# A change to a kernel

A Trainium2 kernel in raw Bass. Each change is traced through the code before it is run; then its result is given, and at the end why.

## The inputs

From the reference program:

~~~python
D_MODEL = 1024
BATCH = 1
SEQ = 256
DEPTH = 2
N_A = DEPTH // 2
N_B = DEPTH - N_A
Q_BLOCK = 128
RMS_EPS = 1e-6
FOX_HEADS = 16
FOX_HEAD_DIM = D_MODEL // FOX_HEADS
FOX_WIDTH = FOX_HEADS * FOX_HEAD_DIM
MLA_HEADS = 16
MLA_NOPE = 64
MLA_ROPE = 32
MLA_V = 64
KV_RANK = 4 * MLA_V
Q_RANK = 12 * MLA_V
ROPE_THETA = 10000.0
D_FF = ((8 * D_MODEL // 3 + 255) // 256) * 256
DEPTH_2 = 1
CHUNK = 64
N_MEM = 256
EPS = 1e-6
SB_HEADS = 8
SB_HEAD_DIM = 64
SB_WIDTH = SB_HEADS * SB_HEAD_DIM
SB_Q_BLOCK = 128
GDN_HEADS = 4
GDN_HEAD_DIM = 128
GDN_WIDTH = GDN_HEADS * GDN_HEAD_DIM
CONV_WIDTH = 4
X_HEADS = 4
X_HEAD_DIM = D_MODEL // X_HEADS
PEER_HEADS = 8
PEER_KEYS = 128
PEER_EXPERTS = PEER_KEYS * PEER_KEYS
PEER_TOPK = 16
PEER_QDIM = 256
PEER_TOKEN_BLOCK = 128
IN_SPLIT_SIZES = (SB_WIDTH, SB_WIDTH, SB_WIDTH, GDN_WIDTH, GDN_WIDTH, GDN_WIDTH, GDN_WIDTH,
                  GDN_HEADS, GDN_HEADS, D_MODEL, D_MODEL)
_drawn_inputs = setup_inputs
def setup_inputs(seed=0):
    out = dict(first_inputs(seed))
    for name, value in second_inputs(seed + 1).items():
        if name != "x":
            out[name + "_2"] = value
    return out
def setup_inputs(seed=0):
    import zlib
    import numpy as np
    out = dict(_drawn_inputs(seed))
    spreads = {}
    factors = {'kv_norm': 4.293,
     'ckv_norm': 3.917,
     'cq_norm': 5.163,
     'gdn_norm_g_2': 4.373,
     'g_cross_2': 6.994,
     'g_mem_2': 6.084,
     'g_final_2': 8.03,
     'g_peer_2': 8.0}
    for name, (base, spread) in spreads.items():
        noise = np.random.default_rng([zlib.crc32(name.encode()), seed]).standard_normal(out[name].shape)
        drawn = base * np.exp(spread * noise) if base else spread * noise
        out[name] = __import__('jax').numpy.asarray(drawn.astype(out[name].dtype))
    for name, factor in factors.items():
        out[name] = (out[name] * factor).astype(out[name].dtype)
    return out
~~~

## The kernel

This version passes the check below. Parts that the changes do not touch are left out, as marked.

~~~python
from contextlib import ExitStack, contextmanager
import numpy as np
import concourse.bass as bass
from concourse import mybir
F32, F32R, U32, I32 = mybir.dt.float32, mybir.dt.float32r, mybir.dt.uint32, mybir.dt.int32
ALU, ACT = mybir.AluOpType, mybir.ActivationFunctionType
AX = mybir.AxisListType.X
ds = bass.ds
P = 128
NT = 2
S = NT * P
D = 1024
KC = D // P
DFF = 2816
FB = DFF // P
EPS = 1e-6
# ... lines 17 to 21 left out
TOPK, PH = 16, 8
# ... lines 23 to 36 left out
NCONST = _at
# ... lines 38 to 72 left out
    def add(self, sem, n=1):
        if self.i is None:
            self.base[sem] = self.base.get(sem, 0) + n
        else:
            self.local[sem] = self.local.get(sem, 0) + n
# ... lines 78 to 81 left out
    def next(self, sem, n=1):
        self.add(sem, n)
        return self.due(sem)
# ... lines 85 to 96 left out
def program(nc, a, out, per_iter):
    with ExitStack() as ctx:
# ... lines 99 to 101 left out
        def sem(name):
            if name not in sems:
                sems[name] = ctx.enter_context(nc.semaphore(name))
            return sems[name]
# ... lines 106 to 109 left out
        ps = ctx.enter_context(nc.psum_tensor("ps", [P, 8, 512], F32))
        CT = sb("CT", [P, NCONST])
        SLOT = [sb(f"SLOT{s}", [P, 4096]) for s in range(4)]
        H = sb("H", [P, NT, D])
        XS = sb("XS", [P, NT, D])
        XT = sb("XT", [P, KC, S])
        XT2 = sb("XT2", [P, KC, S])
        V = sb("V", [P, NT, D])
        OT = sb("OT", [P, KC, S])
        ROWG = sb("ROWG", [P, D])
        GCOL = sb("GCOL", [P, P])
        WF = sb("WF", [P, KC, 16])
        SS = sb("SS", [P, 16])
        RS = sb("RS", [P, 16])
# ... lines 124 to 128 left out
        IDENT = const("ident")
        def arena(off, *shape, parts=P):
            n = int(np.prod(shape))
            v = AR[0:parts, off:off + n]
            assert off + n <= 18200, (off, n)
            if len(shape) == 1:
                return v
            names = "abcde"[:len(shape)]
            return v.rearrange(f"p ({' '.join(names)}) -> p {' '.join(names)}", **{m: k for m, k in zip(names, shape)})
        def halves(off, *shape):
            return view(ARH[:, off:off + int(np.prod(shape))], *shape)
        def view(x, *shape):
            names = "abcde"[:len(shape)]
            return x.rearrange(f"p ({' '.join(names)}) -> p {' '.join(names)}", **{m: k for m, k in zip(names, shape)})
# ... lines 143 to 166 left out
        DG = arena(17920, NT, P)
# ... lines 168 to 182 left out
        VN, OI = view(ROWG[:], NT, 512), V[:, :, 0:512]
        GT = (view(XT2[:].rearrange("p a b -> p (a b)"), NT, D), XS)
        MG = arena(4096, NT, D)
        MEM = arena(8192, NT, D)
        ONX = arena(4096, NT, XD)
        QP = arena(0, 2, S)
        SC, SCR = arena(768, NT, 2, P), arena(1280, NT, 2, P)
        TV, TIF = arena(1792, NT, 2, 16), arena(1920, NT, 2, 16)
        CAND, CANDR = arena(1984, NT, 256), arena(2496, NT, 256)
        BV, PAF, PBF = arena(3008, NT, 16), arena(3104, NT, 16), arena(3136, NT, 16)
        OH = arena(3300, NT, 256)
        GX, AX_, NB = arena(4000, NT, TOPK), arena(4032, NT, TOPK), arena(4064, NT)
# ... lines 195 to 205 stand in the diff
        SMALL = sb("SMALL", [P, 128])
        GSM, AEXP, GDNG = SMALL[:, 0:8], SMALL[:, 8:12], SMALL[:, 12:13]
        GZ, GL, GG = (view(SMALL[:, 16 + 8 * n_:24 + 8 * n_], NT, 4) for n_ in range(3))
        RAW, EX = SMALL[:, 40:72], SMALL[:, 72:104]
        PSCR = sb("PSCR", [P, 16])
        ASCR = sb("ASCR", [P, 64])
        POSI = sb("POSI", [P, S], I32)
        full = {r: [sem(f"full_{r}{b}") for b in range(8)] for r in "va"}
        free = {r: [sem(f"free_{r}{b}") for b in range(8)] for r in "va"}
        here = [sem(f"slot_here{s}") for s in range(4)]
# ... lines 216 to 219 left out
        def inner(x, n):
            shape = list(x.shape)
            names = "abc"[:len(shape) - 1]
            lhs = " ".join(names[:-1]) + f" ({names[-1]} o)"
            return x.rearrange(f"p {lhs} -> p {' '.join(names)} o", o=1).to_broadcast(shape + [n])
# ... lines 225 to 228 left out
        def u_row(j):
            return PAIR[j][:, 0:D]
        def v_row(j):
            return PAIR[j][:, D:2 * D]
        g_at = dict(attn0=0, attn1=8, ffn0=16, ffn1=24, kv=32, ckv=40, cq=42, mix=48, cross=56, mem=64, peer=72, conv=80)
        def gcol(name, k, n):
            o = g_at[name] + k
            return GCOL[:, o:o + n]
# ... lines 237 to 254 left out
        def _(sp):
# ... lines 256 to 261 left out
            def slot(s, *shape):
                return view(SLOT[s][:, 0:int(np.prod(shape))], *shape)
            def row_gain(src):
                sp.wait_ge(sem("rowg_used"), T.due(sem("rowg_used")))
                sp.dma_start(ROWG[:], src.to_broadcast([P, D])).then_inc(sem("rowg_here"), 16)
                T.add(sem("rowg_used"))
# ... lines 268 to 283 left out
            sp.dma_start(IDENT, a["consts"][:, 0:P]).then_inc(sem("ident_here"), 16)
            sp.dma_start(H[:], x_in).then_inc(sem("x_here"), 16)
            for name, src in GAINS:
                r0 = g_at[name]
                sp.dma_start(SLOT[0][r0:r0 + src.shape[0], 0:P], src).then_inc(here[0], 16)
# ... lines 289 to 292 left out
            sp.dma_start(CT[:, P:], a["consts"][:, P:]).then_inc(sem("const_here"), 16)
# ... lines 294 to 349 left out
            for t in range(NT):
                sp.wait_ge(sem("result"), t + 1)
                sp.dma_start(y[:, t, :], H[:, t, :]).then_inc(sem("out_done"), 16)
            sp.wait_ge(sem("out_done"), 16 * NT)
        @block.tensor
        def _(pe):
            T = Tally(pe, "pe", per_iter)
            pending = []
            def first(ins):
                if pending:
                    ins.then_inc(pending.pop(0), 1)
            def take(*banks):
                for b in banks:
                    pe.wait_ge(free["v"][b], T.due(free["v"][b]))
                    pe.wait_ge(free["a"][b], T.due(free["a"][b]))
            evacuated = take
            def release(s):
                pending.append(used[s])
# ... lines 368 to 371 left out
            def group(outp, pairs):
                pairs = list(pairs)
                for n_, (l, r) in enumerate(pairs):
                    m = pe.matmul(outp, l, r, start=(n_ == 0), stop=(n_ == len(pairs) - 1))
                    if n_ < len(pairs) - 1:
                        first(m)
                return m
            def tr(outp, src):
                return pe.transpose(outp, src, IDENT)
            def slot(s, *shape):
                return view(SLOT[s][:, 0:int(np.prod(shape))], *shape)
# ... lines 383 to 392 left out
            def turned(src, n_chunks, banks=(0, 1, 2, 3)):
                pe.wait_ge(sem("xs_ready"), T.next(sem("xs_ready")))
# ... lines 395 to 404 left out
            def norm_t():
                turned(H, KC)
                evacuated(0, 1, 2, 3)
            def cols(X, t, k):
                return X[:, k, t * P:(t + 1) * P]
# ... lines 410 to 427 left out
            def out_end(ready, bank):
                evacuated(bank)
                for t in range(NT):
                    for k in range(ready, KC):
                        m = pe.matmul(ps[:, 6 + t, :], cols(OT, t, k), slot(2, KC, 512)[:, k, :], start=False, stop=(k == KC - 1))
                    m.then_inc(full["v"][6 + t], 1)
                    T.add(free["v"][6 + t])
                release(2)
                row_tile(3, (2, 3), OT)
# ... lines 437 to 733 left out
            for n_, s_ in ((1, 2), (2, 3)):
                pe.wait_ge(here[s_], T.next(here[s_], 16))
# ... lines 736 to 738 left out
            pe.wait_ge(here[0], T.next(here[0], 16))
# ... lines 740 to 746 left out
            def gate_part(n_, b, ks=range(KC)):
                c, t = n_ // 2, n_ % 2
                s_ = 3 - c % 2
                if ks[0] == 0:
                    if t == 0:
                        pe.wait_ge(here[s_], T.next(here[s_], 16))
# ... lines 753 to 831 left out
            def up_part(n_, ks):
                c, t = n_ // 2, n_ % 2
                if n_ == 0 and ks[0] == 0:
                    pe.wait_ge(here[0], T.next(here[0], 16))
# ... lines 836 to 862 left out
            pe.wait_ge(here[1], T.next(here[1], 16))
            for c in range(2):
                for t in range(NT):
                    b = 4 + 2 * c + t
                    take(b)
                    group(ps[:, b, :], ((cols(OT, t, 4 + k), slot(1, 4, D)[:, k, c * 512:(c + 1) * 512]) for k in range(4))).then_inc(full["v"][b], 1)
# ... lines 869 to 879 left out
            def cross_proj():
                for s_, X in ((0, XT), (1, XT2)):
                    pe.wait_ge(here[s_], T.next(here[s_], 16))
# ... lines 883 to 896 left out
            def cross_attend(i, turn_before=True):
# ... lines 898 to 910 left out
                for t in range(NT):
                    m = group(ps[:, 4, t * XD:(t + 1) * XD], ((PT[:, 0, (2 * t + k) * P:(2 * t + k + 1) * P], V[:, k, ds(i * XD, XD)]) for k in range(2)))
                m.then_inc(full["v"][4], 1)
                T.add(free["v"][4])
            def cross_turn():
                evacuated(4)
# ... lines 917 to 923 left out
            evacuated(4, 5, 6, 7)
            flush()
            assert not pending
# ... lines 927 to 929 left out
            assert not pending
            with T.loop("cross", 2) as i:
                cross_scores()
                cross_proj()
                cross_attend(i + 1)
                assert not pending
            cross_scores()
            evacuated(5)
# ... lines 938 to 945 stand in the diff
                take(4 + q)
                group(ps[:, 4 + q, 0:S], ((PW[:, q, k, :], XT[:, k, :]) for k in range(KC))).then_inc(full["a"][4 + q], 1)
                T.add(free["a"][4 + q])
            def match():
                release(0)
                pe.wait_ge(here[1], T.next(here[1], 16))
                evacuated(4, 5)
                take(7)
                for n_ in range(4):
                    t, q = n_ // 2, n_ % 2
                    m = pe.matmul(ps[:, 7, n_ * P:(n_ + 1) * P], QP[:, q, t * P:(t + 1) * P], SUBK[:, q, :], start=True, stop=True)
                    if n_ < 3:
                        first(m)
                m.then_inc(full["v"][7], 1)
                T.add(free["v"][7])
                release(1)
            def mix_v(t, g):
                for j in range(4 * g, 4 * g + 4):
                    pe.wait_ge(sem("diag_ready"), T.next(sem("diag_ready")))
                    for c in range(2):
                        m = pe.matmul(ps[:, 2 * t + c, :], DIAG[:, j, :], v_row(j)[:, c * 512:(c + 1) * 512], start=False, stop=False)
# ... lines 967 to 975 stand in the diff
            assert not pending
            with T.loop("peer", PH - 1) as i:
                query(0)
                mix_v(0, 0)
                query(1)
                mix_v(0, 1)
                match()
# ... lines 983 to 986 left out
                assert not pending
            for t in range(NT):
                for g in range(4):
                    mix_v(t, g)
                for b in (2 * t, 2 * t + 1):
                    pe.matmul(ps[:, b, 0:1], const("zero"), XT[:, 0, 0:1], start=False, stop=True).then_inc(full["v"][b], 1)
                    T.add(free["v"][b])
        @block.scalar
        def _(act):
# ... lines 996 to 998 left out
            def signal(name):
                spare.append(len(spare) % 64)
                act.copy(ASCR[:, spare[-1]:spare[-1] + 1], CT[:, 0:1]).then_inc(sem(name) if isinstance(name, str) else name, 1)
            def root(n=NT):
                act.wait_ge(sem("rms_ready"), T.next(sem("rms_ready")))
                act.activation(RS[:, 0:n], RS[:, 0:n], ACT.Sqrt).then_inc(sem("rstd_ready"), 1)
# ... lines 1005 to 1016 left out
            def turned_probs():
                for hh in range(2):
                    act.wait_ge(full["a"][3 + hh], T.next(full["a"][3 + hh]))
                    act.copy(PT[:, hh, 0:384], ps[:, 3 + hh, 0:384]).then_inc(free["a"][3 + hh], 1)
            def ot_copy(i, b=2):
                act.wait_ge(full["a"][b], T.next(full["a"][b]))
                act.copy(OT[:, ds(i, 1), :].rearrange("p o s -> p (o s)"), ps[:, b, 0:S]).then_inc(free["a"][b], 1)
            def qk_copy(scale):
                act.wait_ge(full["a"][0], T.next(full["a"][0]))
                act.mul(QT[:, 0, :], ps[:, 0, 0:S], scale)
                act.copy(KT[:, 0, :], ps[:, 0, S:2 * S]).then_inc(free["a"][0], 1)
            def high_gu(b):
                act.wait_ge(raw_here[b], T.next(raw_here[b], 32))
                act.copy(WGU[:, b, 0].rearrange("p g k n -> p (g k n)"), SLOT[b][:, 0:2 * KC * P]).then_inc(sem("high_ready"), 1)
            def high_dn(b):
                act.wait_ge(raw_here[2 + b], T.next(raw_here[2 + b], 16))
                act.wait_ge(sem(f"dn_used{b}"), T.due(sem(f"dn_used{b}")))
                act.copy(WDN[:, b, 0, :], SLOT[2 + b][:, 0:D]).then_inc(sem("high_ready"), 1)
# ... lines 1035 to 1038 left out
            def ffn(l):
# ... lines 1040 to 1042 left out
                for g in range(4):
                    act.wait_ge(sem("xt_ready"), T.next(sem("xt_ready")))
                    act.copy(XH[:, 0, 2 * g:2 * g + 2, :], XT[:, 2 * g:2 * g + 2, :]).then_inc(sem("high_ready"), 1)
# ... lines 1046 to 1061 left out
            def fox_copy(h):
# ... lines 1063 to 1069 left out
                act.copy(KT[64:P, 1, :], ps[64:P, 6, 0:S]).then_inc(free["a"][6], 1)
# ... lines 1071 to 1092 left out
            act.copy(KRT[0:96, :], ps[0:96, 4, 0:S]).then_inc(free["a"][4], 1)
            for t in range(NT):
                act.wait_ge(full["a"][t], T.next(full["a"][t]))
                act.copy(KVA[:, t, 0:KVR], ps[:, t, 0:KVR]).then_inc(free["a"][t], 1)
# ... lines 1097 to 1099 left out
            for t in range(NT):
                for c in range(2):
                    b = (2, 3, 6, 7)[2 * t + c]
                    act.wait_ge(full["a"][b], T.next(full["a"][b]))
                    act.copy(KVA[:, t, 384 * c:384 * c + 384], ps[:, b, 0:384]).then_inc(free["a"][b], 1)
            signal("kva_ready")
            root()
            def mla_copy():
                act.wait_ge(full["a"][0], T.next(full["a"][0]))
                act.copy(QRAW[0:96, :, :], view(ps[0:96, 0, :], 2, S)).then_inc(free["a"][0], 1)
                act.wait_ge(full["a"][6], T.next(full["a"][6]))
                act.copy(KT[0:64, :, :], view(ps[0:64, 6, :], 2, S)).then_inc(free["a"][6], 1)
# ... lines 1112 to 1156 left out
            for n_, b in enumerate((0, 7, 2, 3, 4, 5)):
                act.wait_ge(full["a"][b], T.next(full["a"][b]))
                act.copy(PRE[:, 2 * n_:2 * n_ + 2, CONV - 1:], view(ps[:, b, :], 2, S)).then_inc(free["a"][b], 1)
# ... lines 1160 to 1166 left out
            for t in range(NT):
                act.wait_ge(full["a"][6 + t], T.next(full["a"][6 + t]))
                act.activation(V[:, t, 512:], ps[:, 6 + t, :], ACT.Silu).then_inc(free["a"][6 + t], 1)
            act.wait_ge(sem("rnorm_ready"), T.next(sem("rnorm_ready")))
            act.activation(SQ[:], SQ[:], ACT.Sqrt).then_inc(sem("sqrt_ready"), 1)
# ... lines 1172 to 1181 left out
            for t in range(NT):
                act.wait_ge(full["a"][4 + t], T.next(full["a"][4 + t]))
                act.copy(AT[:, t, :], ps[:, 4 + t, :]).then_inc(free["a"][4 + t], 1)
            signal("at_ready")
            gate_out(3, 1)
            for t in range(NT):
                act.wait_ge(full["a"][6 + t], T.next(full["a"][6 + t]))
                act.copy(QKT[:, t, :], ps[:, 6 + t, :]).then_inc(free["a"][6 + t], 1)
            for lev in range(1, 6):
                for t in range(NT):
                    act.wait_ge(full["a"][t], T.next(full["a"][t]))
                    act.copy(PP[:, t, :], ps[:, t, :]).then_inc(free["a"][t], 1)
# ... lines 1194 to 1196 left out
            for t in range(NT):
                act.wait_ge(full["a"][2 + t], T.next(full["a"][2 + t]))
                act.copy(WT[:, t, :], ps[:, 2 + t, :]).then_inc(free["a"][2 + t], 1)
            root(8)
            gate_out(7, 2)
            signal("gt_ready")
            root()
            root()
            def cross_copy():
# ... lines 1206 to 1208 left out
                act.copy(KT[:], view(ps[:, 6, :], 2, S)).then_inc(free["a"][6], 1)
            def cross_turned():
                act.wait_ge(full["a"][3], T.next(full["a"][3]))
                act.copy(PT[:, 0, :], ps[:, 3, :]).then_inc(free["a"][3], 1)
            def cross_out(i):
                act.wait_ge(full["a"][5], T.next(full["a"][5]))
                act.copy(OT[:, ds(i * 2, 2), :], view(ps[:, 5, :], 2, S)).then_inc(free["a"][5], 1)
# ... lines 1216 to 1222 left out
                cross_probs()
                cross_copy()
                cross_turned()
                cross_out(i)
            cross_probs()
# ... lines 1228 to 1234 stand in the diff
            def gate_exp(t):
                act.wait_ge(sem("best_ready"), T.next(sem("best_ready")))
                act.activation(GX[:, t, :], BV[:, t, :], ACT.Exp, bias=NB[:, t:t + 1], accum_out=GS[:, t:t + 1]).then_inc(sem("gate_exp"), 1)
            def gelu(t, g):
                act.wait_ge(sem("dots_ready"), T.next(sem("dots_ready")))
                act.activation(AX_[:, t, 4 * g:4 * g + 4], DOT[:, t, 4 * g:4 * g + 4], ACT.Gelu).then_inc(sem("gelu_ready"), 1)
            def diagonals(t, g):
                act.wait_ge(sem("av_ready"), T.next(sem("av_ready")))
                for j in range(4 * g, 4 * g + 4):
                    act.activation(DIAG[:, j, :], IDENT, ACT.Copy, scale=AV[:, t, j:j + 1]).then_inc(sem("diag_ready"), 1)
            def weigh(t, between=None, after=1):
                for g in range(4):
                    gelu(t, g)
# ... lines 1248 to 1256 stand in the diff
                weigh(0, between=lambda: query_copy(1), after=2)
# ... lines 1258 to 1266 stand in the diff
        @block.gpsimd
        def _(pool):
            T = Tally(pool, "pool", per_iter)
            pool.memset(QT[64:P, 0, :], 0.0)
            pool.memset(QT[0:64, 1, :], 0.0)
# ... lines 1272 to 1285 stand in the diff
            chain = sem("dve_chain")
            TT, TS, STT = dve.tensor_tensor, dve.tensor_scalar, dve.scalar_tensor_tensor
            def settled(*banks):
                for b in banks:
                    dve.wait_ge(free["v"][b], T.due(free["v"][b]))
            def rstd(width, n):
                TS(RS[:, 0:n], SS[:, 0:n], 1.0 / width, EPS, ALU.mult, ALU.add).then_inc(chain, 1)
                dve.wait_ge(chain, T.next(chain))
                dve.reciprocal(RS[:, 0:n], RS[:, 0:n]).then_inc(sem("rms_ready"), 1)
                dve.wait_ge(sem("rstd_ready"), T.next(sem("rstd_ready")))
            spare = []
            def signal(name):
                spare.append(34 + len(spare) % 24)
                dve.tensor_copy(SM[:, spare[-1]:spare[-1] + 1], SM[:, 33:34]).then_inc(sem(name), 1)
            def root_mean(src, w, squared=False):
                if squared:
                    m = TT(SS[:, 0:NT], SS[:, 10:10 + NT], SS[:, 10 + NT:10 + 2 * NT], ALU.add)
                else:
                    for t in range(NT):
                        m = STT(XS[:, t, 0:w], src[:, t, 0:w], 1.0, src[:, t, 0:w], ALU.mult, ALU.mult, accum_out=SS[:, t:t + 1])
# ... lines 1306 to 1308 left out
            def scaled(src, w, squared=False):
                root_mean(src, w, squared)
                for t in range(NT):
                    m = TS(DG[:, t, :], IDENT, RS[:, t:t + 1], None, ALU.mult)
                return m
            def gained_rows(dst):
                for t in range(NT):
                    m = STT(dst[:, t, :], H[:, t, :], RS[:, t:t + 1], ROWG[:], ALU.mult, ALU.mult)
                return m
            def gained(X, name, n_chunks, banks=(0, 1, 2, 3), X2=None, name2=None):
                for g in range(n_chunks // 2):
# ... lines 1320 to 1324 left out
                    TT(X[:, 2 * g:2 * g + 2, :], src, inner(gcol(name, 2 * g, 2), S), ALU.mult).then_inc(free["v"][b], 1)
                    T.add(free["v"][b])
            def norm(name, X=None, X2=None, name2=None, src=None, squared=True):
                scaled(H if src is None else src, D, squared).then_inc(sem("xs_ready"), 1)
                gained(XT if X is None else X, name, KC, X2=X2, name2=name2)
            def values(banks_of):
                for c in range(2):
                    for t in range(NT):
                        b = banks_of(c, t)
                        dve.wait_ge(full["v"][b], T.next(full["v"][b]))
                        dve.tensor_copy(V[:, t, c * 512:(c + 1) * 512], ps[:, b, :]).then_inc(free["v"][b], 1)
                        T.add(free["v"][b])
            def residual(banks_of=lambda c, t: 2 * c + t, order=None):
                for c in range(2):
                    for t in range(NT):
                        b = banks_of(c, t)
                        dve.wait_ge(full["v"][b], T.next(full["v"][b]))
                        half = H[:, t, c * 512:(c + 1) * 512]
                        TT(half, half, ps[:, b, :], ALU.add).then_inc(free["v"][b], 1)
                        T.add(free["v"][b])
                        settled(b)
                        m = STT(XS[:, t, c * 512:(c + 1) * 512], half, 1.0, half, ALU.mult, ALU.mult, accum_out=SS[:, 10 + NT * c + t:11 + NT * c + t])
                m.then_inc(chain, 1)
                dve.wait_ge(chain, T.next(chain))
# ... lines 1349 to 1354 left out
            def attend_tail(i):
                for hh in range(2):
                    dve.wait_ge(sem("probs_ready"), T.next(sem("probs_ready")))
                dve.reciprocal(SM[:, 16:24], SM[:, 8:16]).then_inc(chain, 1)
# ... lines 1359 to 1372 left out
            def low_dn(b):
                dve.wait_ge(sem("high_ready"), T.next(sem("high_ready")))
                low(WDN[:, b, 1, :], SLOT[2 + b][:, 0:D], WDN[:, b, 0, :]).then_inc(used[2 + b], 1)
# ... lines 1376 to 1388 left out
            def ffn(l):
                scaled(H, D, squared=True).then_inc(sem("xs_ready"), 1)
                for g in range(4):
                    dve.wait_ge(full["v"][g], T.next(full["v"][g]))
                    TT(XT[:, 2 * g:2 * g + 2, :], view(ps[:, g, :], 2, S), inner(gcol(f"ffn{l}", 2 * g, 2), S), ALU.mult).then_inc(free["v"][g], 1)
# ... lines 1394 to 1419 left out
            scaled(H, D).then_inc(sem("xs_ready"), 1)
# ... lines 1421 to 1432 left out
            STT(LF[:], LF[:], 0.0, LF2[:], ALU.min, ALU.subtract).then_inc(chain, 1)
# ... lines 1434 to 1439 left out
            TS(CUMT[:], ps[0:16, 5, 0:S], -1.0, None, ALU.mult).then_inc(free["v"][5], 1)
# ... lines 1441 to 1444 left out
            def fox_scores(i):
                for hh in range(2):
                    dve.wait_ge(full["v"][1 + hh], T.next(full["v"][1 + hh]))
                    STT(LG[:, hh, 0:P], ps[:, 1 + hh, 0:P], CQ[:, 0, ds(i * 2 + hh, 1)], CAUSAL[:, P:2 * P], ALU.add, ALU.add)
                    STT(LG[:, hh, P:3 * P], ps[:, 1 + hh, P:3 * P], CQ[:, 1, ds(i * 2 + hh, 1)], CAUSAL, ALU.add, ALU.add).then_inc(free["v"][1 + hh], 1)
# ... lines 1450 to 1469 left out
            TS(ang, posf, const("inv_freq", 96), None, ALU.mult).then_inc(chain, 1)
            dve.wait_ge(chain, T.next(chain))
            MAGIC = 12582912.0
            for n_, quarter in ((0, 0.25), (1, 0.0)):
                x, k = ANG[R96, n_, :], posf
                TS(k, ang, 1.0 / TWO_PI, quarter, ALU.mult, ALU.add).then_inc(chain, 1)
                dve.wait_ge(chain, T.next(chain))
                TS(k, k, MAGIC, None, ALU.add).then_inc(chain, 1)
                dve.wait_ge(chain, T.next(chain))
                TS(k, k, MAGIC, None, ALU.subtract).then_inc(chain, 1)
                dve.wait_ge(chain, T.next(chain))
                STT(x, k, -PI_PARTS[0], ang, ALU.mult, ALU.add).then_inc(chain, 1)
                dve.wait_ge(chain, T.next(chain))
                STT(x, k, -PI_PARTS[1], x, ALU.mult, ALU.add).then_inc(chain, 1)
                dve.wait_ge(chain, T.next(chain))
                STT(x, k, -PI_PARTS[2], x, ALU.mult, ALU.add).then_inc(chain, 1)
                dve.wait_ge(chain, T.next(chain))
                TS(x, x, quarter * TWO_PI, 3.1415925, ALU.add, ALU.min).then_inc(chain, 1)
# ... lines 1488 to 1496 left out
            scaled(KVA, KVR).then_inc(sem("xs_ready"), 1)
# ... lines 1498 to 1513 left out
            scaled(KVA, QR).then_inc(sem("xs_ready"), 1)
# ... lines 1515 to 1608 left out
            STT(GG, GZ, -1.0, outer(AEXP, NT), ALU.mult, ALU.mult).then_inc(chain, 1)
            dve.wait_ge(chain, T.next(chain))
            signal("g_ready")
            for n_ in range(4):
                dve.wait_ge(full["v"][4 + n_], T.next(full["v"][4 + n_]))
                TS(SQ[:, 2 * n_:2 * n_ + 2, :], view(ps[:, 4 + n_, :], 2, S), EPS, None, ALU.add).then_inc(free["v"][4 + n_], 1)
                T.add(free["v"][4 + n_])
            settled(4, 5, 6, 7)
            dve.reciprocal(SQ[:], SQ[:]).then_inc(sem("rnorm_ready"), 1)
# ... lines 1618 to 1639 left out
            for t in range(NT):
                dve.wait_ge(full["v"][t], T.next(full["v"][t]))
                TT(view(KBG[:, t, :], GH, P), view(ps[:, t, :], GH, P), inner(BE[:, t, :], P), ALU.mult)
                TT(view(KD[:, t, :], GH, P), view(ps[:, t, :], GH, P), inner(EX[:, 8 + 4 * t:12 + 4 * t], P), ALU.mult).then_inc(free["v"][t], 1)
                T.add(free["v"][t])
            for t in range(NT):
                dve.wait_ge(full["v"][2 + t], T.next(full["v"][2 + t]))
                TT(view(VB[:, t, :], GH, P), view(ps[:, 2 + t, :], GH, P), inner(BT[:, t, :], P), ALU.mult).then_inc(free["v"][2 + t], 1)
                T.add(free["v"][2 + t])
            settled(2, 3)
            for t in range(NT):
                dve.wait_ge(full["v"][4 + t], T.next(full["v"][4 + t]))
                TT(view(AA[:, t, :], GH, P), view(ps[:, 4 + t, :], GH, P), inner(BT[:, t, :], P), ALU.mult).then_inc(chain, 1)
# ... lines 1653 to 1663 left out
            for t in range(NT):
# ... lines 1665 to 1668 left out
                TT(view(UI[:, t, :], GH, P), outer(IDENT, GH), view(UI[:, t, :], GH, P), ALU.subtract).then_inc(chain, 1)
# ... lines 1670 to 1688 left out
            for c in range(4):
# ... lines 1690 to 1696 left out
                TT(view(ST, GH, P), view(ST, GH, P), inner(EX[:, 16 + 4 * c:20 + 4 * c], P), ALU.mult).then_inc(chain, 1)
# ... lines 1698 to 1709 left out
                half = slice(c // 2 * 512, c // 2 * 512 + 512)
                TT(MG[:, c % 2, half], ps[:, c, :], GT[0][:, c % 2, half], ALU.mult).then_inc(free["v"][c], 1)
# ... lines 1712 to 1715 left out
            dve.tensor_reduce(SS[:, 0:8], VN[:].rearrange("p t (h d) -> p (t h) d", h=GH), AX, ALU.add).then_inc(chain, 1)
# ... lines 1717 to 1722 left out
            TT(OI[:], OI[:], V[:, :, 512:], ALU.mult).then_inc(chain, 1)
            dve.wait_ge(chain, T.next(chain))
            signal("og_ready")
            for g in range(2):
                dve.wait_ge(full["v"][g], T.next(full["v"][g]))
                TS(OT[:, 4 + 2 * g:6 + 2 * g, :], view(ps[:, g, :], 2, S), GDNG, None, ALU.mult).then_inc(free["v"][g], 1)
                T.add(free["v"][g])
            dve.wait_ge(sem("gt_ready"), T.next(sem("gt_ready")))
            for c in range(2):
                for t in range(NT):
                    b = 4 + 2 * c + t
                    half = XS[:, t, c * 512:(c + 1) * 512]
                    dve.wait_ge(full["v"][b], T.next(full["v"][b]))
                    TT(half, ps[:, b, :], half, ALU.mult).then_inc(free["v"][b], 1)
                    T.add(free["v"][b])
            settled(*range(8))
            TT(MG[:], MG[:], XS[:], ALU.add).then_inc(chain, 1)
# ... lines 1740 to 1746 left out
            scaled(MEM, D).then_inc(sem("xs_ready"), 1)
            residual()
            gained(XT2, "mem", KC, (4, 5, 6, 7))
            settled(4, 5, 6, 7)
            scaled(H, D, squared=True).then_inc(sem("xs_ready"), 1)
            values(lambda c, t: 4 + 2 * c + t)
            gained(XT, "cross", KC)
            def cross_scores():
# ... lines 1755 to 1757 left out
                settled(1)
                dve.tensor_reduce(SM[:, 0:2], view(LG[:, 0, :], 2, S), AX, ALU.max, negate=True).then_inc(sem("max_ready"), 1)
            def cross_tail():
                dve.wait_ge(sem("probs_ready"), T.next(sem("probs_ready")))
                dve.reciprocal(SM[:, 16:18], SM[:, 8:10]).then_inc(chain, 1)
                dve.wait_ge(chain, T.next(chain))
                dve.wait_ge(full["v"][4], T.next(full["v"][4]))
                for t in range(NT):
                    m = TS(ONX[:, t, :], ps[:, 4, t * XD:(t + 1) * XD], SM[:, 16 + t:17 + t], None, ALU.mult)
                m.then_inc(free["v"][4], 1)
                T.add(free["v"][4])
            with T.loop("cross", 3) as i:
                cross_scores()
# ... lines 1771 to 1789 stand in the diff
                    dve.tensor_copy(SM[:, spare[-1]:spare[-1] + 1], SM[:, 33:34])
                def top16(sets, values_, replaced, vals, idx):
                    bear()
                    for s_ in sets:
                        m = dve.max(vals(s_)[:, 0:8], values_(s_))
# ... lines 1795 to 1797 left out
                    for s_ in sets:
                        dve.max_index(idx(s_)[:, 0:8], vals(s_)[:, 0:8], values_(s_))
                        m = dve.match_replace(replaced(s_), vals(s_)[:, 0:8], values_(s_), -3.0e38)
# ... lines 1801 to 1803 left out
                    for s_ in sets:
                        m = dve.max(vals(s_)[:, 8:16], replaced(s_))
# ... lines 1806 to 1808 left out
                    for s_ in sets:
                        m = dve.max_index(idx(s_)[:, 8:16], vals(s_)[:, 8:16], replaced(s_))
                    m.then_inc(chain, 1)
                    dve.wait_ge(chain, T.next(chain))
                top16(range(2), lambda q: SC[:, t, q, :], lambda q: SCR[:, t, q, :], lambda q: TV[:, t, q, :], lambda q: TIX[:, t, q, :])
                dve.tensor_copy(TIF[:, t], TIX[:, t])
                TT(view(CAND[:, t, :], 16, 16), inner(TV[:, t, 0, :], 16), outer(TV[:, t, 1, :], 16), ALU.add).then_inc(chain, 1)
# ... lines 1816 to 1819 left out
                TS(NB[:, t:t + 1], BV[:, t, 0:1], -1.0, None, ALU.mult).then_inc(sem("best_ready"), 1)
# ... lines 1821 to 1837 left out
                STT(PAF[:, t, :], PAF[:, t, :], float(P), PBF[:, t, :], ALU.mult, ALU.add).then_inc(chain, 1)
# ... lines 1839 to 1845 left out
            def gates(t):
                dve.wait_ge(sem("gate_exp"), T.next(sem("gate_exp")))
                dve.reciprocal(GR[:, t:t + 1], GS[:, t:t + 1]).then_inc(chain, 1)
                dve.wait_ge(chain, T.next(chain))
                TS(GX[:, t, :], GX[:, t, :], GR[:, t:t + 1], None, ALU.mult).then_inc(chain, 1)
# ... lines 1851 to 1863 left out
            def finish(t):
                for b in (2 * t, 2 * t + 1):
                    dve.wait_ge(full["v"][b], T.next(full["v"][b]))
                for c in range(2):
                    b = 2 * t + c
                    half, square = H[:, t, c * 512:(c + 1) * 512], XT[:, 4 * t + 2 * c:4 * t + 2 * c + 2, :]
                    TT(half, half, ps[:, b, :], ALU.add).then_inc(free["v"][b], 1)
                    T.add(free["v"][b])
                    settled(b)
                    m = STT(square.rearrange("p a b -> p (a b)"), half, 1.0, half, ALU.mult, ALU.mult, accum_out=SS[:, c:c + 1])
                m.then_inc(chain, 1)
                dve.wait_ge(chain, T.next(chain))
                TT(SS[:, 2:3], SS[:, 0:1], SS[:, 1:2], ALU.add).then_inc(chain, 1)
                dve.wait_ge(chain, T.next(chain))
                TS(RS[:, t:t + 1], SS[:, 2:3], 1.0 / D, EPS, ALU.mult, ALU.add).then_inc(chain, 1)
                dve.wait_ge(chain, T.next(chain))
                dve.reciprocal(RS[:, t:t + 1], RS[:, t:t + 1]).then_inc(sem("rms_ready"), 1)
                dve.wait_ge(sem("rstd_ready"), T.next(sem("rstd_ready")))
# ... lines 1882 to 1889 stand in the diff
                    route(t)
            unit(0)
            unit(1, between=lambda: finish(0))
            finish(1)
PER_ITER = {
    "sp:fox": dict(slot_used0=1, slot_used1=1),
# ... lines 1896 to 1900 left out
    "sp:route": dict(slot_used0=1, slot_used1=1),
# ... lines 1902 to 1911 left out
    "pe:peer": dict(slot_here0=16, free_a4=1, diag_ready=32, free_a5=1, slot_here1=16, free_v7=1),
# ... lines 1913 to 1928 left out
        gathered6=32, gathered7=32, gelu_ready=8, gathered8=32, gathered9=32, gathered10=32, gathered11=32, gathered12=32,
# ... lines 1930 to 1954 left out
~~~

## The check

Each version is built for the chip and then run in the instruction-level simulator with its race detector on. The run must end, and the outputs must be finite and agree with the reference within bounds. A version can fail by a data race, a semaphore race, a deadlock, NaN or inf, wrong values, a read of memory that it has not written, or a refusal by the build. The simulator fills memory that was never written with NaN and refuses most reads of bytes that still belong to an earlier tile.

## Change 1, to the kernel above

~~~diff
--- before.py
+++ after.py
@@ -195,11 +195,14 @@
         GS, GR = arena(4068, NT), arena(4072, NT)
         DOT, AV = arena(4080, NT, TOPK), arena(4112, NT, TOPK)
         DIAG = arena(5600, RING, P)
+        DGP = arena(4608, NT, P)
         SUBK = arena(7650, 2, P)
         PW = view(XT2[:].rearrange("p a b -> p (a b)"), 2, KC, P)
-        PAIR = [SLOT[j // 2][:, (j % 2) * 2 * D:(j % 2 + 1) * 2 * D] for j in range(8)]
+        PAIR = [SLOT[j // 2][:, (j % 2) * 2 * D:(j % 2 + 1) * 2 * D] for j in range(4)]
         PAIR += [AR[:, 7960 + 2 * D * j:7960 + 2 * D * (j + 1)] for j in range(5)]
-        PAIR += [OT[:].rearrange("p a b -> p (a b)"), XS[:].rearrange("p a b -> p (a b)"), CT[:, 256:256 + 2 * D]]
+        PAIR += [XS[:].rearrange("p a b -> p (a b)"), CT[:, 256:256 + 2 * D]]
+        LATE = len(PAIR)
+        PAIR += [SLOT[2 + j // 2][:, (j % 2) * 2 * D:(j % 2 + 1) * 2 * D] for j in range(4)] + [OT[:].rearrange("p a b -> p (a b)")]
         TIX, BP, PA, PB = (sb(n_, s_, U32) for n_, s_ in (("TIX", [P, NT, 2, 16]), ("BP", [P, NT, 16]), ("PA", [P, NT, 16]), ("PB", [P, NT, 16])))
         IX = sb("IX", [P, NT, TOPK], U32)
         BA, BT, BE = sb("BA", [P, NT, 8]), sb("BT", [P, NT, 4]), sb("BE", [P, NT, 4])
@@ -938,8 +941,61 @@
             out_begin(4)
             cross_attend(3)
             cross_turn()
-            out_end(4, 5)
-            norm_t()
+            evacuated(5)
+            def co(s_, b, t, ks):
+                w = slot(s_, KC, 512)
+                for k in ks:
+                    m = pe.matmul(ps[:, b, :], cols(OT, t, k), w[:, k, :], start=(k == 0), stop=(k == KC - 1))
+                    if k < KC - 1:
+                        first(m)
+                m.then_inc(full["v"][b], 1)
+                T.add(free["v"][b])
+            def tile_turned(t, banks):
+                pe.wait_ge(sem("xs_ready"), T.next(sem("xs_ready")))
+                for g, b in enumerate(banks):
+                    take(b)
+                    for n_ in range(4):
+                        k = 4 * g + n_
+                        m = pe.matmul(ps[:, b, n_ * P:(n_ + 1) * P], H[:, t, k * P:(k + 1) * P], DGP[:, t, :], start=True, stop=True)
+                        if n_ < 3:
+                            first(m)
+                    m.then_inc(full["v"][b], 1)
+                    T.add(free["v"][b])
+            def tile_query(t, banks, b_):
+                own = slice(t * P, (t + 1) * P)
+                if t == 0:
+                    pe.wait_ge(here[0], T.next(here[0], 16))
+                    pe.wait_ge(here[1], T.next(here[1], 16))
+                evacuated(*banks)
+                for q in range(2):
+                    take(4 + q)
+                    group(ps[:, 4 + q, 0:P], ((PW[:, q, k, :], XT[:, k, own]) for k in range(KC))).then_inc(full["a"][4 + q], 1)
+                    T.add(free["a"][4 + q])
+                if t == 1:
+                    release(0)
+                evacuated(4, 5)
+                take(b_)
+                for q in range(2):
+                    m = pe.matmul(ps[:, b_, q * P:(q + 1) * P], QP[:, q, own], SUBK[:, q, :], start=True, stop=True)
+                    if q == 0:
+                        first(m)
+                m.then_inc(full["v"][b_], 1)
+                T.add(free["v"][b_])
+                if t == 1:
+                    release(1)
+            co(2, 6, 0, range(4, KC))
+            pe.wait_ge(here[3], T.next(here[3], 16))
+            take(2)
+            co(3, 2, 0, range(KC))
+            co(2, 7, 1, range(4, KC))
+            release(2)
+            tile_turned(0, (0, 1))
+            tile_query(0, (0, 1), 0)
+            take(3)
+            co(3, 3, 1, range(KC))
+            pending.append(sem("co_used"))
+            tile_turned(1, (1, 2))
+            tile_query(1, (1, 2), 7)
             def query(q):
                 if q == 0:
                     pe.wait_ge(here[0], T.next(here[0], 16))
@@ -967,9 +1023,6 @@
                         if c == 0:
                             first(m)
                     m.then_inc(ring_used[j], 1)
-            query(0)
-            query(1)
-            match()
             take(0, 1, 2, 3)
             for b in range(4):
                 first(pe.matmul(ps[:, b, :], const("zero"), XT[:, 0:2, :], start=True, stop=False))
@@ -1228,7 +1281,9 @@
             cross_turned()
             cross_out(2)
             cross_out(3)
-            root()
+            def root_of(t):
+                act.wait_ge(sem("rms_ready"), T.next(sem("rms_ready")))
+                act.activation(RS[:, t:t + 1], RS[:, t:t + 1], ACT.Sqrt).then_inc(sem("rstd_ready"), 1)
             def query_copy(q):
                 act.wait_ge(full["a"][4 + q], T.next(full["a"][4 + q]))
                 act.copy(QP[:, q, :], ps[:, 4 + q, 0:S]).then_inc(free["a"][4 + q], 1)
@@ -1248,9 +1303,11 @@
                     diagonals(t, g)
                     if g == after and between:
                         between()
-            query_copy(0)
-            query_copy(1)
-            for t in range(NT):
+            for t in range(NT):
+                root_of(t)
+                for q in range(2):
+                    act.wait_ge(full["a"][4 + q], T.next(full["a"][4 + q]))
+                    act.copy(QP[:, q, t * P:(t + 1) * P], ps[:, 4 + q, 0:P]).then_inc(free["a"][4 + q], 1)
                 gate_exp(t)
             with T.loop("peer", PH - 1) as i:
                 query_copy(0)
@@ -1258,9 +1315,6 @@
                 gate_exp(0)
                 weigh(1)
                 gate_exp(1)
-            def root_of(t):
-                act.wait_ge(sem("rms_ready"), T.next(sem("rms_ready")))
-                act.activation(RS[:, t:t + 1], RS[:, t:t + 1], ACT.Sqrt).then_inc(sem("rstd_ready"), 1)
             weigh(0)
             weigh(1, between=lambda: root_of(0))
             root_of(1)
@@ -1272,14 +1326,16 @@
             pool.memset(KT[64:P, 0, :], 0.0)
             pool.memset(KT[0:64, 1, :], 0.0).then_inc(sem("pads_ready"), 1)
             pairs = a["peer_uv"]
-            def gather(t):
+            def gather(t, first=False):
                 pool.wait_ge(sem("expert_ready"), T.next(sem("expert_ready")))
                 for j in range(RING):
+                    if j == LATE and first:
+                        pool.wait_ge(sem("co_used"), 1)
                     pool.wait_ge(ring_used[j], T.next(ring_used[j]))
                     pool.indirect_dma_start(PAIR[j], None, pairs, bass.IndirectOffsetOnAxis(IX[:, t, j:j + 1], 0)).then_inc(gathered[j], 16)
-            for _ in range(PH):
+            for n_ in range(PH):
                 for t in range(NT):
-                    gather(t)
+                    gather(t, first=(n_ == 0 and t == 0))
         @block.vector
         def _(dve):
             T = Tally(dve, "dve", per_iter)
@@ -1771,19 +1827,49 @@
                 cross_tail()
             cross_scores()
             cross_tail()
-            residual(lambda c, t: (6, 2)[c] + t)
-            norm("peer")
+            def grown(t, c, b):
+                dve.wait_ge(full["v"][b], T.next(full["v"][b]))
+                half = H[:, t, c * 512:(c + 1) * 512]
+                TT(half, half, ps[:, b, :], ALU.add).then_inc(free["v"][b], 1)
+                T.add(free["v"][b])
+                settled(b)
+                return STT(V[:, t, c * 512:(c + 1) * 512], half, 1.0, half, ALU.mult, ALU.mult, accum_out=SS[:, 10 + NT * c + t:11 + NT * c + t])
+            def tile_norm(t, banks):
+                own = slice(t, t + 1)
+                TT(SS[:, own], SS[:, 10 + t:11 + t], SS[:, 12 + t:13 + t], ALU.add).then_inc(chain, 1)
+                dve.wait_ge(chain, T.next(chain))
+                TS(RS[:, own], SS[:, own], 1.0 / D, EPS, ALU.mult, ALU.add).then_inc(chain, 1)
+                dve.wait_ge(chain, T.next(chain))
+                dve.reciprocal(RS[:, own], RS[:, own]).then_inc(sem("rms_ready"), 1)
+                dve.wait_ge(sem("rstd_ready"), T.next(sem("rstd_ready")))
+                TS(DGP[:, t, :], IDENT, RS[:, own], None, ALU.mult).then_inc(sem("xs_ready"), 1)
+                for g, b in enumerate(banks):
+                    dve.wait_ge(full["v"][b], T.next(full["v"][b]))
+                    TT(XT[:, 4 * g:4 * g + 4, t * P:(t + 1) * P], view(ps[:, b, :], 4, P), inner(gcol("peer", 4 * g, 4), P), ALU.mult).then_inc(free["v"][b], 1)
+                    T.add(free["v"][b])
+            def tile_rows(t):
+                STT(V[:, t, :], H[:, t, :], RS[:, t:t + 1], ROWG[:], ALU.mult, ALU.mult).then_inc(chain, 1)
+                dve.wait_ge(chain, T.next(chain))
+            def tile_scores(t, b):
+                dve.wait_ge(full["v"][b], T.next(full["v"][b]))
+                dve.tensor_copy(SC[:, t], view(ps[:, b, 0:2 * P], 2, P)).then_inc(free["v"][b], 1)
+                T.add(free["v"][b])
+                settled(b)
+            grown(0, 0, 6)
+            grown(0, 1, 2).then_inc(chain, 1)
+            dve.wait_ge(chain, T.next(chain))
+            tile_norm(0, (0, 1))
+            grown(1, 0, 7)
             dve.wait_ge(sem("rowg_here"), T.next(sem("rowg_here"), 16))
-            gained_rows(V).then_inc(chain, 1)
-            dve.wait_ge(chain, T.next(chain))
-            signal("rowg_used")
+            tile_rows(0)
+            tile_scores(0, 0)
             def scores():
                 dve.wait_ge(full["v"][7], T.next(full["v"][7]))
                 dve.tensor_copy(SC[:], view(ps[:, 7, :], NT, 2, P)).then_inc(free["v"][7], 1)
                 T.add(free["v"][7])
                 settled(7)
-            def route(t):
-                if t == 0:
+            def route(t, ready=False):
+                if t == 0 and not ready:
                     scores()
                 def bear():
                     spare.append(34 + len(spare) % 24)
@@ -1882,8 +1968,14 @@
                 if t == 0:
                     dve.wait_ge(sem("rowg_here"), T.next(sem("rowg_here"), 16))
                 STT(H[:, t, :], H[:, t, :], RS[:, t:t + 1], ROWG[:], ALU.mult, ALU.mult).then_inc(sem("result"), 1)
-            for t in range(NT):
-                route(t)
+            route(0, ready=True)
+            grown(1, 1, 3).then_inc(chain, 1)
+            dve.wait_ge(chain, T.next(chain))
+            tile_norm(1, (1, 2))
+            tile_rows(1)
+            signal("rowg_used")
+            tile_scores(1, 7)
+            route(1, ready=True)
             with T.loop("peer", PH - 1) as i:
                 for t in range(NT):
                     unit(t)
~~~

### Trace

1. Hunks in order.
 - Buffers: `DGP` is arena words 4608 to 4864. `PAIR` is reordered: j 0-3 are SLOT0/1, 4-8 AR, 9 XS, 10 CT, then `LATE` = 11, 11-14 SLOT2/3, 15 OT.
 - PE: `out_end` and `norm_t` become `co`, `tile_turned` and `tile_query` on banks 6, 2, 7, 3, (0,1), 4, 5, 0, (1,2), 7. The standalone `query(0)`, `query(1)`, `match()` go.
 - ACT: `root()` becomes `root_of(t)`, with per-tile QP copies before `gate_exp(t)`.
 - Pool: one wait on `co_used`.
 - DVE: `residual` and `norm` become `grown`, `tile_norm`, `tile_rows`, `tile_scores`. `route` gains `ready`, and `rowg_used` moves later.

2. Does the ring still have 16 pieces? 4+5+2 = 11 = `LATE`, and 4+1 more make 16. OT and XS hold 8*256 = 2*1024 = 2048 words each. SLOT pieces end at 4096. AR pieces end at 7960+5*2048 = 18200, the asserted limit. Every index appears once.

3. Is DGP live memory elsewhere? ONX is 4096 to 4608, so DGP starts where it ends. AV ends at 4144, DIAG starts at 5600. An arena cut in the omitted lines could overlap, but the first DGP write follows `full["v"][6]` and `full["v"][2]`. PE issued those after all cross matmuls and `evacuated(5)`, and PE matmuls complete in program order, so PE's cross readers are finished, as is ACT's `cross_out(3)`.

4. Output projection. `co(2, 6, 0, range(4, KC))` uses start False for k=4..7, continuing `out_begin(4)`. `co(3, 2, 0, range(KC))` starts at k=0. Columns: banks 6+t carry c=0, banks 2+t carry c=1, which equals the old `(6, 2)[c] + t`. OT chunks 6 and 7 come from `cross_out(3)`, waited on by `evacuated(5)`. Slot 3 is waited on with `here[3]`; the omitted `row_tile` presumably held that wait and a release of 3. Printed SP route counts name only slots 0 and 1, so no printed wait needs `used[3]`.

5. Semaphore counts per bank, PE then DVE.
 - v6: co; `grown(0,0,6)`.
 - v2: co, turned(1) second bank; `grown(0,1,2)`, `tile_norm(1)`.
 - v7: co, scores 1; `grown(1,0,7)`, `tile_scores(1,7)`.
 - v3: co; `grown(1,1,3)`.
 - v0: turned(0), scores 0; `tile_norm(0)`, `tile_scores(0,0)`.
 - v1: turned(0), turned(1); both `tile_norm`.
 Each increment has a DVE consumer in the same order, and each PE reuse goes through `take`. a4 and a5 fire twice, matching two ACT copies each. rms_ready, rstd_ready and xs_ready are 2 on both sides.

6. PSUM groups. `tile_turned` puts four start=True matmuls in one bank, disjoint columns, each a closed group. Clearing bits does no harm there, since nothing accumulates afterwards. Scores in bank 0 and 7 behave likewise. The final `take(0, 1, 2, 3)` precedes the zero matmuls that open the accumulators. No bank is entered by PE while DVE still reads it.

7. Tile 0 by hand on DVE. `grown(0,0,6)` and `grown(0,1,2)` write SS[10] and SS[12], and the chain wait follows. `tile_norm` adds `SS[:, 10 + t]` and `SS[:, 12 + t]`; each dependent step has a chain or rstd wait, as the Vector page requires for same-engine read-after-write. Tile 1 uses SS[11] and SS[13], with the chain on the last. RS[0] and RS[1] are separate columns.

8. Is V free as square scratch? PE reads V in `cross_attend(3)`; its final matmul raises full v4, and `cross_tail` waited on that. `tile_rows(0)` then overwrites V[:,0] after the chain wait. `grown(1,*)` touches V[:,1] only, and `tile_rows(1)` follows a chain wait.

9. Does H change under PE? `tile_turned(0)` reads H[:,0], and `grown(1,0)` writes H[:,1]. PE reads H[:,1] only after the second xs_ready, which follows `grown(1,1)` and its chain wait. XT is written by token halves; PE waits on `evacuated(*banks)` before reading its half.

10. Operand shapes. View of a bank as (4,128) against `inner(gcol("peer", 4*g, 4), P)` gives [P,4,128] both sides. One PSUM input only. QP copies are 128 wide, from columns 0:128 of banks 4 and 5. SC[:, t] is [P,2,128] and matches the 256 columns copied.

11. Pending list. `release(2)` is consumed in `tile_turned(0)`. `co_used` goes out on the first matmul of `tile_turned(1)`. `release(0)` at t=1 is appended after both query groups and goes out on the q=0 scores matmul. `release(1)` goes out on the first zero matmul. The following assert holds.

12. Gathers start early: are their targets free? Tile 0's gather can run while PE still has `co(3, 3, 1)` to do, which reads SLOT3 and OT; SLOT2 was read before. The three sit at j ≥ 11, and Pool waits `co_used` ≥ 1 at j=11. That increment completes after the last `co` matmul because matmuls complete in order. SLOT0/1, XS and AR from 7960 have no tile 1 reader: SUBK ends at 7906, PW is in XT2, scratch moved from XS to V. CT from 256 on could be overwritten before `route(1)` finished in the passing order too, and of CT the new tile code reads only IDENT.

13. Cycles? Pool waits `co_used`, which needs xs_ready number 2, which needs `route(0)`, `grown(1,1)` and ACT `root_of(1)`. ACT first passes `gate_exp(0)`, fed by best_ready in `route(0)`. No printed step there waits on a gather. The pool's first `ring_used` wait asks for 1; where that comes from is not printed, and the change leaves the count per index alone.

14. ROWG. The old `rowg_used` did not wait for the queries; the new one follows `route(0)`, hence `here[0]` and `here[1]`. If SP queued the final row gain ahead of PW and SUBK it would block on it. Those SP lines are left out, so no cycle is established. Within the printed code, `tile_rows(1)` is chained before the signal, so the reload cannot race.

15. Weighing: no printed line leads to a fault. The main residual risks are the SP queue order of step 14 and unseen arena neighbours. The riskiest new access is the early gather into SLOT2/3 and OT, closed by `pool.wait_ge(sem("co_used"), 1)`. The forecast is a pass.

Verdict before the run: it passes the check (chance of passing: 77 in 100).

### Result

The version passed the check. It also gave the right result on a Trainium2 chip.

## Why change 1 passed

A near version failed with a data race:

~~~text
RaceCondition: Single-core race (core 0)
WRITE(SLOT3) without proper synchronization with prior op READ(SLOT3) which is PE instruction #4489, but this WRITE is only synchronized with PE instructions through #4488. The current op is SDMA packets on SWDGE queue 0 (qPoolDynamic) engines 0,1,2,3,4,5,6,7,8,9,10,11,12,13,14,15 (#6 on engine 0).
Prior Instruction I-3808 :  PE Matmult wait:S[free_a3]>=25 out=[dt.float32@ps_set+1536:[[4096, 128], [1, 512]]] in=[dt.float32@SLOT3_set:[[4096, 128], [1, 512]], dt.float32@OT_set+128:[[2048, 128], [1, 128]]] start_tensor_calc=True stop_tensor_calc=False tile_size=(128, 128) tile_position=(0, 0) 
[cut]
~~~

From that version to this one:

~~~diff
--- before.py
+++ after.py
@@ -196,9 +196,12 @@
         DOT, AV = arena(4080, NT, TOPK), arena(4112, NT, TOPK)
         DIAG = arena(5600, RING, P)
+        DGP = arena(4608, NT, P)
         SUBK = arena(7650, 2, P)
         PW = view(XT2[:].rearrange("p a b -> p (a b)"), 2, KC, P)
-        PAIR = [SLOT[j // 2][:, (j % 2) * 2 * D:(j % 2 + 1) * 2 * D] for j in range(8)]
+        PAIR = [SLOT[j // 2][:, (j % 2) * 2 * D:(j % 2 + 1) * 2 * D] for j in range(4)]
         PAIR += [AR[:, 7960 + 2 * D * j:7960 + 2 * D * (j + 1)] for j in range(5)]
-        PAIR += [OT[:].rearrange("p a b -> p (a b)"), XS[:].rearrange("p a b -> p (a b)"), CT[:, 256:256 + 2 * D]]
+        PAIR += [XS[:].rearrange("p a b -> p (a b)"), CT[:, 256:256 + 2 * D]]
+        LATE = len(PAIR)
+        PAIR += [SLOT[2 + j // 2][:, (j % 2) * 2 * D:(j % 2 + 1) * 2 * D] for j in range(4)] + [OT[:].rearrange("p a b -> p (a b)")]
         TIX, BP, PA, PB = (sb(n_, s_, U32) for n_, s_ in (("TIX", [P, NT, 2, 16]), ("BP", [P, NT, 16]), ("PA", [P, NT, 16]), ("PB", [P, NT, 16])))
         IX = sb("IX", [P, NT, TOPK], U32)
@@ -954,5 +957,5 @@
                     for n_ in range(4):
                         k = 4 * g + n_
-                        m = pe.matmul(ps[:, b, n_ * P:(n_ + 1) * P], H[:, t, k * P:(k + 1) * P], DG[:, t, :], start=True, stop=True)
+                        m = pe.matmul(ps[:, b, n_ * P:(n_ + 1) * P], H[:, t, k * P:(k + 1) * P], DGP[:, t, :], start=True, stop=True)
                         if n_ < 3:
                             first(m)
@@ -991,5 +994,5 @@
             take(3)
             co(3, 3, 1, range(KC))
-            release(3)
+            pending.append(sem("co_used"))
             tile_turned(1, (1, 2))
             tile_query(1, (1, 2), 7)
@@ -1324,12 +1327,14 @@
             pool.memset(KT[0:64, 1, :], 0.0).then_inc(sem("pads_ready"), 1)
             pairs = a["peer_uv"]
-            def gather(t):
+            def gather(t, first=False):
                 pool.wait_ge(sem("expert_ready"), T.next(sem("expert_ready")))
                 for j in range(RING):
+                    if j == LATE and first:
+                        pool.wait_ge(sem("co_used"), 1)
                     pool.wait_ge(ring_used[j], T.next(ring_used[j]))
                     pool.indirect_dma_start(PAIR[j], None, pairs, bass.IndirectOffsetOnAxis(IX[:, t, j:j + 1], 0)).then_inc(gathered[j], 16)
-            for _ in range(PH):
+            for n_ in range(PH):
                 for t in range(NT):
-                    gather(t)
+                    gather(t, first=(n_ == 0 and t == 0))
         @block.vector
         def _(dve):
@@ -1829,5 +1834,5 @@
                 T.add(free["v"][b])
                 settled(b)
-                return STT(XS[:, t, c * 512:(c + 1) * 512], half, 1.0, half, ALU.mult, ALU.mult, accum_out=SS[:, 10 + NT * c + t:11 + NT * c + t])
+                return STT(V[:, t, c * 512:(c + 1) * 512], half, 1.0, half, ALU.mult, ALU.mult, accum_out=SS[:, 10 + NT * c + t:11 + NT * c + t])
             def tile_norm(t, banks):
                 own = slice(t, t + 1)
@@ -1838,5 +1843,5 @@
                 dve.reciprocal(RS[:, own], RS[:, own]).then_inc(sem("rms_ready"), 1)
                 dve.wait_ge(sem("rstd_ready"), T.next(sem("rstd_ready")))
-                TS(DG[:, t, :], IDENT, RS[:, own], None, ALU.mult).then_inc(sem("xs_ready"), 1)
+                TS(DGP[:, t, :], IDENT, RS[:, own], None, ALU.mult).then_inc(sem("xs_ready"), 1)
                 for g, b in enumerate(banks):
                     dve.wait_ge(full["v"][b], T.next(full["v"][b]))
~~~

The easiest place to break is the first tile's gather. `route(0, ready=True)` lets Pool start once tile 0 is routed, while PE may still run `co(3, 3, 1, range(KC))` on SLOT3 and OT.

The near version's message shows that race. The SWDGE write to SLOT3 was ordered with PE only through #4488, and the read was #4489. Its output `ps_set+1536` is bank 3 and its input `OT_set+128` is tile 1 at k=0, so it is the first matmul of that call. There Pool had only `expert_ready` and `ring_used`, and `release(3)` signalled a semaphore that no printed `gather` line waits on.

This version puts SLOT2, SLOT3 and OT at ring places 11 to 15. Before place 11 it waits on `pool.wait_ge(sem("co_used"), 1)`. The increment sits on the first matmul of `tile_turned(1, (1, 2))`, and the TensorE page says matmuls complete in program order, so all eight of the call's reads are done.

Places 0 to 10 need no such wait because tile 1's scratch left them. `DG` at 17920 lies inside the last AR piece (16152 to 18200), so `DGP` at 4608 replaces it. The squares go to `V` instead of `XS`, which is place 9. Those two hazards in the near version are likely but not run. The chip run was correct for this version; the near version's chip behaviour is not run.

The trace in hindsight. Step 12 decided it: it named the early gather, its three late targets and the wait, and used in-order matmul completion. It did not mention that the old `DG` lay inside a gathered AR piece, though it cleared that range.

Step 4 ("presumably held that wait"), step 13's source of the first `ring_used` count and step 14's SP order rested on left-out lines. The pass shows no deadlock from those orders, and no race from the unseen arena neighbours of step 3 in the run made. It does not show how the left-out lines achieve this.

To carry over. When work is split so that a DMA ring can start refilling earlier, list for each ring buffer each engine's last reader or writer that may not have completed, and find a wait on the DMA's own queue whose increment completes after it, or see that the access has moved out of the ring.
